# A change to a kernel

A Trainium2 kernel in raw Bass. Each change is traced through the code before it is run; then its result is given, and at the end why.

## The inputs

From the reference program:

~~~python
D_MODEL = 2048
BATCH = 1
SEQ = 256
DEPTH = 1
MOBA_HEADS = 8
MOBA_HEAD_DIM = 128
MOBA_WIDTH = MOBA_HEADS * MOBA_HEAD_DIM
MOBA_BLOCK = 256
MOBA_TOPK = 3
MOBA_Q_CHUNK = 64
PARTIAL_ROPE_DIM = MOBA_HEAD_DIM // 4
MLA_HEADS = 8
MLA_NOPE_DIM = 128
MLA_ROPE_DIM = 64
MLA_V_DIM = 128
MLA_Q_RANK = 512
MLA_KV_RANK = 256
MLA_WIDTH = MLA_HEADS * MLA_V_DIM
MLA_Q_BLOCK = 128
ROPE_THETA = 500000.0
D_FF = -(-8 * D_MODEL // (3 * 256)) * 256
EPS = 1e-6
N_BRANCHES = 2
IN_SIZES = (MOBA_WIDTH, MOBA_WIDTH, MOBA_WIDTH, MLA_Q_RANK, MLA_KV_RANK, MLA_ROPE_DIM, N_BRANCHES * D_MODEL)
IN_COLS = sum(IN_SIZES)
GLA_HEADS = 4
GLA_DK = 128
GLA_DV = 256
GLA_RANK = 16
GLA_TAU = 16.0
GLA_CHUNK = 64
DIFF_HEADS = 4
DIFF_DQK = 128
DIFF_DV = 2 * DIFF_DQK
Q_BLOCK = 128
D_FF_2 = 5632
CONV_W = 3
GLA_QK = GLA_HEADS * GLA_DK
GLA_V = GLA_HEADS * GLA_DV
DIFF_QK = DIFF_HEADS * 2 * DIFF_DQK
DIFF_V = DIFF_HEADS * DIFF_DV
MIX_WIDTH = GLA_V + DIFF_V
IN_COLS_2 = sum(IN_SPLITS)
def setup_inputs(seed=0):
    out = dict(first_inputs(seed))
    for name, value in second_inputs(seed + 1).items():
        if name != "x":
            out[name + "_2"] = value
    return out
def setup_inputs(seed=0):
    import zlib
    import numpy as np
    out = dict(_drawn_inputs(seed))
    spreads = {}
    factors = {'attn_norm': 5.311,
     'q_norm': 8.0,
     'kv_norm': 8.0,
     'b_alpha_2': 2.754,
     'lambda_q1_2': 8.0,
     'conv_b_2': 4.983,
     'ffn_norm': 8.0}
    for name, (base, spread) in spreads.items():
        noise = np.random.default_rng([zlib.crc32(name.encode()), seed]).standard_normal(out[name].shape)
        drawn = base * np.exp(spread * noise) if base else spread * noise
        out[name] = __import__('jax').numpy.asarray(drawn.astype(out[name].dtype))
    for name, factor in factors.items():
        out[name] = (out[name] * factor).astype(out[name].dtype)
    return out
~~~

## The kernel

This version passes the check below. Parts that the changes do not touch are left out, as marked.

~~~python
from contextlib import ExitStack
import numpy as np
import concourse.bass as bass
from concourse import mybir
F32 = mybir.dt.float32
F32R = mybir.dt.float32r
I32 = mybir.dt.int32
ALU = mybir.AluOpType
ACT = mybir.ActivationFunctionType
AX = mybir.AxisListType
ds = bass.ds
P = 128
TT = 2
T = P * TT
W = 512
CK = 2
RING = 4
# ... lines 18 to 22 left out
KD = D // P
DT = D // W
DFF = 5632
KF = DFF // P
# ... lines 27 to 40 left out
GH, GK, GV, GR = 4, 128, 256, 16
# ... lines 42 to 55 left out
A0, E0, H0, B0, R0, M0 = 0, 8192, 22528, 26624, 34816, 47104
END = 53200
V_ATT, V_Q, V_KV, V_FFN, V_FIN, V_PRE2, V_PRE3, V_BAL, V_GLA, V_DIF, V_ROWS = 0, 16, 20, 22, 38, 54, 70, 86, 90, 92, 94
V_CW, V_CB = 94, 94 + 3 * KF
V_ALL = V_CB + KF
S_K = dict(out=(0, 3, 5), ffn=(0, 2, 4, 5), ffn2=(0, 3, 5))
# ... lines 62 to 64 left out
D_RUNS = (D_S, D_S2)
E_AGAIN = (7, 11)
E_FORMS = tuple(sorted(D_S2[:4] + E_AGAIN))
PLACES = ((1, 0, 3, 5, 2, 4), (0, 1, 2, 4, 3, 5))
# ... lines 69 to 74 stand in the diff
        self.no, self.run, self.stage, self.i, self.nk, self.forms = no, run, stage, i, nk, forms
        self.c0, self.g0, self.t0, self.par = c0, g0, t0, t0 % 2
        self.wide = stage in ("out", "ffn", "ffn2")
    def chunk(self, k, h):
        return self.c0 + 2 * k + h
    def set(self, k):
        return self.g0 + self.forms.index(k)
def places(runs):
    slots, prev, turn = [], [], []
    for order, (n, skips) in zip(PLACES, runs):
        at, start = 0, len(slots)
        for c in range(start, start + n):
            at += c in skips
            slot = order[at % 6]
            before = [b for b in range(start, c) if slots[b] == slot]
# ... lines 90 to 97 left out
    def at(self, k):
        if self.per == 0 or (isinstance(self.i, int) and self.i == 0):
            return self.start + k
        return self.i * self.per + (self.start + k)
    def low(self, k):
        return self.start + k + (self.per * self.i if isinstance(self.i, int) else self.per)
class Chain:
    def __init__(self, eng, sem):
        self.eng, self.sem, self.base, self.k = eng, sem, 0, 0
# ... lines 107 to 110 left out
    def end(self, turns):
# ... lines 112 to 136 left out
def two_blocks(nc, a, out):
    ctx = ExitStack()
    with ctx:
# ... lines 140 to 142 left out
        def sem(name):
            return ctx.enter_context(nc.semaphore(name))
        def at(name, word, shape, dt=F32):
            return nc.alloc_sbuf_tensor_at(name, [P] + shape, dt, offset=base + 4 * word)
        xa = [at("xa_hi", A0, [KD, T], F32R), at("xa_lo", A0 + 4096, [KD, T], F32R)]
        xb = [at("xb_hi", B0, [KD, T], F32R), at("xb_lo", B0 + 4096, [KD, T], F32R)]
# ... lines 149 to 151 left out
        ff_hi = at("ff_top_hi", A0 + KF * T, [KF, T], F32R)
        f0 = A0 + KF * T
        xf = at("xf", f0, [3, 2, 4, P], F32R)
        xf_raw = at("xf_raw", f0, [3, 2, 4, P])
        xo = at("xo", M0 + 2048, [1, 2, 4, P], F32R)
        xo_raw = at("xo_raw", M0 + 2048, [1, 2, 4, P])
        tf = at("tf", f0 + 3072, [2, 2, 3, W], F32R)
        tf_raw = at("tf_raw", f0 + 3072, [2, 2, 3, W])
        dsum = at("dsum", f0 + 9216, [TT, W])
        usum = at("usum", f0 + 10240, [TT, W])
        td = at("td", B0, [2, 3, W], F32R)
        td_raw = at("td_raw", B0, [2, 3, W])
# ... lines 164 to 167 left out
        wf = at("wf", R0, [6, 2, CK, W], F32R)
        wf_raw = at("wf_raw", R0, [6, 2, CK, W])
# ... lines 170 to 268 left out
        turned = sem("turned")
        hi_side = sem("hi_side")
        side = sem("side")
        x_in = [sem(f"x_in{j}") for j in range(8)]
# ... lines 273 to 279 stand in the diff
        tile_sum, gate_ok, ff_out = sem("tile_sum"), sem("gate_ok"), sem("ff_out")
        ef_sum, ef_hi, ef_lo = sem("ef_sum"), sem("ef_hi"), sem("ef_lo")
        again_sum, again_hi, again_lo = sem("again_sum"), sem("again_hi"), sem("again_lo")
        a_turned, b_turned, a_in, b_in = sem("a_turned"), sem("b_turned"), sem("a_in"), sem("b_in")
# ... lines 284 to 357 left out
        w_gate, w_up, w_down = rows_of(a["w_gate"]), rows_of(a["w_up"]), rows_of(a["w_down"])
# ... lines 359 to 381 left out
        for run, stages_of in enumerate((("out", "ffn", "down"), ("ffn2", "down2"))):
            tile0 = PH[stages_of[0]][1]
            for stage in stages_of:
                first = F_FIRST if stage == "ffn2" else 0
                for i in range(first, dict(out=DT // 2, ffn=FT, ffn2=FT, down=DT // 2, down2=DT // 2)[stage]):
                    nk, forms = KD // CK, S_K.get(stage)
                    if stage in ("down", "down2"):
                        nk, forms = KF // CK, E_FORMS if stage == "down2" and i else D_RUNS[run]
                    elif i == first:
                        forms = dict(out=O_S, ffn=E_S, ffn2=S_K["ffn2"][1:])[stage]
# ... lines 392 to 398 left out
        out0, out1, f0, f1 = run_b[:4]
        ffn_b = run_b[3:-2]
        d0, d1, e0, e1 = run_b[-2], run_b[-1], run_c[-2], run_c[-1]
# ... lines 402 to 404 left out
        f_slot, f_prev, f_turn = places(((ends[0], skips), (ends[1] - ends[0], ())))
        F_OLD = PH["out"][0]
        F_OLD2 = PH["ffn2"][0] + 2 * F_FIRST * KD // CK
        def last_in(slot, run=0):
            return max(c for c in range(ends[run]) if f_slot[c] == slot) + 1
        def old_use(p, c):
            start = (F_OLD, F_OLD2)[p.run]
            return max(n for n in range(start - RING, start) if n % RING // 2 == f_slot[c] % 2) + 1
# ... lines 413 to 415 left out
        def forms_due(stage, q):
            before = ("out", "ffn", "ffn2").index(stage)
            return sum(len(S_K[s]) for s in ("out", "ffn", "ffn2")[:before]) + q + 1
# ... lines 419 to 421 left out
        def sums_of(p):
            return (dsum, usum) if p.wide else (dsum_d, usum_d)
        def t_set(p, k):
# ... lines 425 to 438 stand in the diff
        def gains(row, n=4):
            return [vec[:, row + q:row + q + 1] for q in range(n)]
        def stages(item):
            return 2 * (item + 1)
        def needs(c, t):
            if c < RING:
                return HALVES.index((t, c // 2)) + 1
            return HALVES.index((1, c // 2)) + 1
# ... lines 447 to 449 left out
        def _(sp):
# ... lines 451 to 454 left out
            def load(n, c, src):
                slot = (n.start + c) % RING
# ... lines 457 to 459 left out
                sp.dma_start(raw[:, slot, :, 0:w], src).then_inc(raw_in[slot], 16)
# ... lines 461 to 501 left out
            def pair_chunks(p):
                for k in range(p.nk):
                    for h in range(2):
                        c = p.chunk(k, h)
                        slot = f_slot[c]
                        if f_prev[c] is not None:
                            sp.wait_ge(f_used, f_prev[c] + 1)
                        else:
                            sp.wait_ge(lo_ready if slot < 2 else chunk_used, old_use(p, c))
                        w, col = {"out": (w_out, (2 * p.i + h) * W), "ffn": ((w_gate, w_up)[h], p.i * W), "down": (w_down, (2 * p.i + h) * W),
                                  "ffn2": (w_f2, h * DFF + p.i * W), "down2": (w_fo2, (2 * p.i + h) * W)}[p.stage]
                        sp.dma_start(wf_raw[:, slot, 1, :, :], w[:, CK * k:CK * k + CK, col:col + W])\
                            .then_inc(f_in[slot], 16)
            for p in run_b:
                pair_chunks(p)
            for c in range(RING):
                slot = (PH["in2a"][0] + c) % RING
                sp.wait_ge(f_used, last_in(slot // 2))
                sp.dma_start(raw[:, slot, :, :], w_in2[:, CK * c:CK * c + CK, 0:W]).then_inc(raw_in[slot], 16)
            plain("in2a", w_in2, 0, KD, 1)
            slot = PH["ga"][0] % RING
            sp.wait_ge(lo_ready, PH["ga"][0] - RING + 1)
            sp.dma_start(raw_ga[:, slot, :, 0:GR], w_in2[:, :, C2["ga"]:C2["ga"] + GR]).then_inc(raw_in[slot], 16)
# ... lines 525 to 544 left out
        def _(pe):
# ... lines 546 to 553 left out
            def tile(n, c0, k, x, tile_no, par, width=W, k0=0, sides=None, hook=None, beside=None):
                for c in range(k // CK):
# ... lines 556 to 561 left out
                    if sides is not None and c % 2 == 0:
                        pe.wait_ge(side, sides + c // 2 + 1)
                    slot = (n.start + c0 + c) % RING
                    pe.wait_ge(lo_ready, n.at(c0 + c + 1))
                    for kk in range(CK):
                        kb = c * CK + kk
                        for t in range(TT):
                            xh = x[0][:, k0 + kb, t * P:(t + 1) * P]
                            xl = x[1][:, k0 + kb, t * P:(t + 1) * P]
                            o = acc[par][:, t, 0:width]
                            wh, wl = hi[:, slot, kk, 0:width], lo[:, slot, kk, 0:width]
# ... lines 573 to 576 left out
            def by_token(n, c0, k, x, tile_no, par, first, halves=None, side_of=None, hook=None, half_done=None):
                last_c = k // CK - 1
                def products(c, t):
                    slot = (n.start + c0 + c) % RING
                    for kk in range(CK):
                        kb = c * CK + kk
                        xh = x[0][:, kb, t * P:(t + 1) * P]
                        xl = x[1][:, kb, t * P:(t + 1) * P]
                        o = acc[par][:, t, :]
                        wh, wl = hi[:, slot, kk, :], lo[:, slot, kk, :]
# ... lines 587 to 590 left out
                def chunk(c, ts, used):
                    if c == 0 and 0 in ts and tile_no.low(0) >= 2:
                        pe.wait_ge(acc_free[par], tile_no.at(0))
                    if hook and (c, ts[0]) in hook:
                        hook[(c, ts[0])]()
                    if 0 in ts:
                        pe.wait_ge(lo_ready, n.at(c0 + c + 1))
                    for t in ts:
                        if side_of is not None:
                            pe.wait_ge(side_of, needs(c, t))
                        last = products(c, t)
                    if used:
                        last.then_inc(chunk_used, 1)
                    return last
# ... lines 605 to 728 left out
            def head_products(c, kk, t):
                kb, slot = c * CK + kk, (n0 + c) % RING
                xh, xl = (xa[j][:, kb, t * P:(t + 1) * P] for j in range(2))
# ... lines 732 to 771 left out
            for j in range(3):
                if j == 1:
                    turn(i0 + 1, stg, 0, blocks=2)
                if j == 0:
                    pe.wait_ge(side, i0 + 1)
                tile(Count(n0), 2 * j, 4, ct, tiles_of(t0 + j), (t0 + j) % 2)
            n0, t0, _, per = PH["ukv"]
            pe.wait_ge(side, i0 + 2)
# ... lines 780 to 804 left out
            for i in pairs(pe, DT):
                n = Count(n0, i, 2 * per)
                if isinstance(i, int):
                    pe.wait_ge(y_done, MH)
                    tile(n, 0, 8, xb, tiles_of(t0), t0 % 2, beside=lambda c: mla_steps(4 * KD // CK + c))
                    pe.wait_ge(y_done, 2 * MH)
                else:
                    tile(n, 0, 8, xb, tiles_of(t0, i, 2), t0 % 2)
                tile(n, per, 8, xb, tiles_of(t0 + 1, i, 2), (t0 + 1) % 2, k0=8,
                     hook=None if isinstance(i, int) else {0: lambda: turn(i + (i0 - 1), stg, 0)})
            i1, i2 = PH["out"][2], PH["ffn"][2]
            bank_p1, bank_q7 = misf[0][:, 0:W], misf[0][:, W:2 * W]
            bank_q5, bank_q6 = misf[1][:, 0:W], misf[1][:, W:2 * W]
            def product(o, x, wh, wl, first, end):
                nc.tensor.matmul(o, x[0], wh, start=first, stop=False)
                nc.tensor.matmul(o, x[0], wl, start=False, stop=False)
                return nc.tensor.matmul(o, x[1], wh, start=False, stop=end)
            def touch(p, name, begun):
                if name in begun:
                    return False
                begun.add(name)
                first = p is runs[p.run][0]
                if name in ("c11", "c21") and not {"c11", "c21"} & (begun - {name}):
                    if first:
                        pe.wait_ge(acc_free[p.par], evictions(p.run, p.par))
                    else:
                        pe.wait_ge(tile_sum, 4 * p.no - 2)
                if name in ("c12", "c22") and not {"c12", "c22"} & (begun - {name}):
                    if first:
                        pe.wait_ge(acc_free[1 - p.par], evictions(p.run, 1 - p.par))
                    else:
                        pe.wait_ge(tile_sum, 4 * p.no)
                turned_out = FT if not p.wide else max(p.i - F_FIRST, 0) if p.stage != "out" else 0
                if name == "p1" and p in (out0, f1):
                    pe.wait_ge(side, i1 if p is out0 else i2)
                if p.no and name == "p1":
                    pe.wait_ge(p1_out, p.no)
                    if p.run and turned_out:
                        pe.wait_ge(a_in, turned_out)
                if p.no and name == "q7":
                    pe.wait_ge(x_ok, p.no)
                if p.no and name == "q5":
                    pe.wait_ge(y_ok, p.no)
                    if turned_out:
                        pe.wait_ge(b_in if p.run else ff_out, turned_out)
                return True
            def operand(p, kb, t):
                x = xa if p.stage == "out" else xb if p.wide else [ff_hi, ff_lo]
                return [x[j][:, kb, t * P:(t + 1) * P] for j in range(2)]
            def forms(p, k):
                if p.wide:
                    return [[x_place(p.stage, S_K[p.stage].index(k))[0][:, j, f, :] for j in range(2)] for f in range(4)]
                if p.run:
                    place = AGAIN_PLACE if p is e1 and k in E_AGAIN else D_S2.index(k)
                    return [[ef4[:, place, j, f, :] for j in range(2)] for f in range(4)]
                return [operand(p, 2 * k, 1)] + [[ef[:, D_S.index(k), j, f, :] for j in range(2)] for f in range(3)]
            def strassen(p, k, begun):
                ca, cb, g = p.chunk(k, 0), p.chunk(k, 1), p.set(k)
                end = k == p.forms[-1]
                late = "c11" not in begun
                sa, sb = f_slot[ca], f_slot[cb]
                b11, b21 = ([wf[:, sa, j, kk, :] for j in range(2)] for kk in range(2))
                t3, b22 = ([wf[:, sb, j, kk, :] for j in range(2)] for kk in range(2))
                tt = t_set(p, k)[0]
                t1, t2, t4 = ([tt[:, j, f, :] for j in range(2)] for f in range(3))
# ... lines 870 to 880 stand in the diff
                    pe.wait_ge(again_lo, E_AGAIN.index(k) + 1)
                if p in (d0, e0):
                    pe.wait_ge(ef_lo, len(D_S) * p.run + D_RUNS[p.run].index(k) + 1)
                product(bank_q7, form[FD], *t3, touch(p, "q7", begun), end)
                if not late:
                    product(c12, form[FG], *b22, False, False).then_inc(f_used, 1)
                pe.wait_ge(t_lo, g + 1)
                product(bank_q5, form[FE], *t1, touch(p, "q5", begun), end)
                product(bank_q6, form[FF_], *t2, touch(p, "q6", begun), end)
                if late:
                    product(c11, a12, *b21, touch(p, "c11", begun), False).then_inc(f_used, 1)
                    product(c12, form[FG], *b22, touch(p, "c12", begun), False).then_inc(f_used, 1)
                product(c21, a22, *t4, touch(p, "c21", begun), False).then_inc(t_used, 1)
            def plain_pair(p, k, begun, between=None):
                end = k == p.nk - 1
                for h, names in enumerate((("c11", "c21"), ("c12", "c22"))):
                    if h and between:
# ... lines 898 to 904 stand in the diff
                            last = product(outs[t], operand(p, 2 * k + kk, t), *w2, touch(p, names[t], begun),
                                           end and kk == 1)
                    last.then_inc(f_used, 1)
            i3 = PH["down"][2]
            def strip(j):
                return hres[:, :, j * W:(j + 1) * W]
            def turn_strip2(p):
                turn(i1 + 2, strip(2), 0)
            for p in run_b:
                begun = set()
                for k in range(p.nk):
                    if p is out0 and k == 1:
                        pe.wait_ge(side, i1 - 1)
                        turn(i1 - 1, stg, 0)
                    if p is out0 and k % 2 == 0:
                        pe.wait_ge(side, i1 - DT + k // 2 + 1)
                    if p is out1 and k == p.nk - 1:
                        pe.wait_ge(y_ok, p.no + 1)
                        for j in range(2):
                            turn(i1 + j, strip(j), j)
                    if p is f0 and k % 2 == 0:
                        pe.wait_ge(side, i1 + k // 2 + 1)
# ... lines 927 to 934 left out
                    if p is d0 and k % 2 == 0:
                        pe.wait_ge(side, i2 + k // 2 + 1)
# ... lines 937 to 953 left out
            for kb in range(KD):
                o = misf[1][0:GR, 0:T]
                wh, wl = (x[:, n1 % RING, kb, 0:GR] for x in (hi_ga, lo_ga))
# ... lines 957 to 968 left out
            def gla_steps(g):
                h = due(g, GLA_FIRST, GLA_PERIOD, 0, GH)
                if h is not None:
                    if h == 0:
                        pe.wait_ge(side, i4)
# ... lines 974 to 1027 left out
            for j in range(NB):
                def beside(c, j=j):
# ... lines 1030 to 1034 left out
                    if j == NB - 1 and c == 7:
                        pe.wait_ge(side, i4 + 1)
                        turn(i4 + 1, o_strips[1], 1)
                tile(Count(n0), j * per, KD, xb, tiles_of(t0 + j), (t0 + j) % 2, beside=beside)
            def last_items(c):
                if c == 3:
                    turn(i4 + 2, o_strips[2], 0)
                if c == 4:
                    pe.wait_ge(side, i4 + 2)
# ... lines 1044 to 1076 left out
            for p in run_c:
                begun = set()
                for k in range(p.nk):
# ... lines 1080 to 1089 left out
                    if p is e0 and k % 2 == 0:
                        pe.wait_ge(side, i6 + k // 2 + 1)
                    if p is e1 and k >= p.nk - 3:
                        continue
                    if k in p.forms:
                        strassen(p, k, begun)
                    else:
                        plain_pair(p, k, begun, between)
            last_three = [(k, h) for k in range(e1.nk - 3, e1.nk) for h in range(2)]
            for t in range(TT):
# ... lines 1100 to 1106 stand in the diff
                                       k == e1.nk - 1 and kk == 1)
                    if k == e1.nk - 1:
                        last.then_inc(down2_part, 1)
        @block.scalar
        def _(act):
# ... lines 1112 to 1114 left out
            def split(n, c, width=W):
                slot = (n.start + c) % RING
                act.wait_ge(raw_in[slot], landed(n, c))
                if n.low(c) >= RING:
                    act.wait_ge(chunk_used, n.at(c - RING + 1))
                nc.scalar.activation(hi[:, slot, :, 0:width], raw[:, slot, :, 0:width], ACT.Copy)\
# ... lines 1121 to 1142 left out
            def half_hi(h, halves, dst, turned_ok, hi_ok, row):
                t, j = halves[h]
                act.wait_ge(turned_ok, h + 1)
                for q in range(4):
                    last = nc.scalar.activation(dst[0][:, 4 * j + q, t * P:(t + 1) * P],
                                                half_bank(h)[:, q * P:(q + 1) * P], ACT.Copy,
                                                scale=vec[:, row + 4 * j + q:row + 4 * j + q + 1])
# ... lines 1150 to 1155 left out
            def x0_hi_block(q):
                return nc.scalar.activation(xa[0][:, q, 0:P], x0_place(q), ACT.Copy,
                                            scale=vec[:, V_ATT + q:V_ATT + q + 1])
            act.wait_ge(c0_in, 16)
            nc.scalar.activation(hi[:, n0 % RING, 0, :], raw[:, n0 % RING, 0, :], ACT.Copy).then_inc(c0_hi, 1)
# ... lines 1161 to 1165 left out
            nc.scalar.activation(hi[:, n0 % RING, 1, :], raw[:, n0 % RING, 1, :], ACT.Copy).then_inc(hi_ready, 1)
# ... lines 1167 to 1192 left out
            def attention_steps(g, first, head0, b, out, diff):
                n = due(g, first, PERIOD, 2, GH)
                if n is not None:
                    for s in range(2):
# ... lines 1197 to 1199 left out
                        nc.scalar.activation(b["qk"][s][:, :, :].rearrange("p a b -> p (a b)"),
                                             misf[s][:, 0:W], ACT.Copy).then_inc(head_qk, 1)
# ... lines 1202 to 1223 left out
            def head_out(n, s, head0=MH):
                nc.scalar.activation(xb[0][:, head0 + 2 * n + s, :], misf[s][:, 0:T], ACT.Copy).then_inc(y_hi, 1)
            def moba_out(n, s):
                head_out(n, s, 0)
            def sigmoid(par, col):
                for t in range(TT):
                    nc.scalar.activation(gates[:, t, col:col + W], acc[par][:, t, :], ACT.Sigmoid,
                                         scale=rs_x[:, t:t + 1]).then_inc(acc_free[par], 1)
# ... lines 1232 to 1254 left out
            for c in range(6):
                if c == LEAD:
# ... lines 1257 to 1261 left out
                    nc.scalar.activation(kr[:, :, :], stg[:, :, KVR:W_CKV], ACT.Copy).then_inc(squares, 1)
# ... lines 1263 to 1283 left out
            for c in range(4 * per):
# ... lines 1285 to 1292 left out
                if c == MLA_FIRST:
                    act.wait_ge(krt_turned, 1)
                    nc.scalar.activation(qrt[:, :, :], mis[0][:, :, :], ACT.Copy)
                    nc.scalar.activation(krt[:, :, :], mis[1][:, 0:2, :], ACT.Copy).then_inc(krt_in, 1)
# ... lines 1297 to 1300 left out
            for i in pairs(act, DT):
                n = Count(n0, i, 2 * per)
                first = isinstance(i, int)
# ... lines 1304 to 1312 left out
            i1, i2 = PH["out"][2], PH["ffn"][2]
            def x_form_hi(stage, q):
                act.wait_ge(xf_sum, forms_due(stage, q))
                x, raw_x = x_place(stage, q)
                nc.scalar.activation(x[:, 0, :, :], raw_x[:, 1, :, :], ACT.Copy).then_inc(xf_hi, 1)
            def h_squares(j):
                act.wait_ge(staged, stages(i1 + j))
# ... lines 1320 to 1323 left out
            def h_hi(j):
                side_hi(i1 + j, xb, 4 * j, gains(V_FFN + 4 * j), pair=j % 2)
            def f_hi_of(p, k, h):
                c = p.chunk(k, h)
                act.wait_ge(f_in[f_slot[c]], 16 * f_turn[c])
# ... lines 1329 to 1340 stand in the diff
                act.wait_ge(tile_sum, 4 * p.no + 2)
                act.wait_ge(rstd_ok, 3)
                for t in range(TT):
                    last = nc.scalar.activation(dsum[:, t, :], dsum[:, t, :], ACT.Silu, scale=rs_h[:, t:t + 1])
                last.then_inc(gate_ok, 1)
            def ff_copy(m):
                act.wait_ge(turned, i2 + m + 1)
                for half in range(2):
                    last = nc.scalar.activation(ff_raw[:, 4 * m + 2 * half:4 * m + 2 * half + 2, :],
                                                mis[1][:, 2 * half:2 * half + 2, :], ACT.Copy)
                last.then_inc(ff_out, 1)
            def ff_split_hi(m, run=0):
                act.wait_ge(ff_out, FT * run + m + 1)
                act.wait_ge(ef_sum, len(D_S) * run + sum(k // 2 <= m for k in D_RUNS[run]))
                nc.scalar.activation(ff_hi[:, 4 * m:4 * m + 4, :], ff_raw[:, 4 * m:4 * m + 4, :], ACT.Copy)\
                    .then_inc(hi_side, 1)
                for q, k in enumerate(D_RUNS[run]):
                    if k // 2 == m:
                        dst, src = (ef4, ef4_raw) if run else (ef, ef_raw)
                        nc.scalar.activation(dst[:, q, 0, :, :], src[:, q, 1, :, :], ACT.Copy).then_inc(ef_hi, 1)
            def p1_copy(p):
                act.wait_ge(t_used, p.set(p.forms[-1]) + 1)
# ... lines 1363 to 1370 left out
                elif p in (out1, f0):
                    act.wait_ge(staged, stages(i1 + 2 * p.no - 2))
                elif p is d1:
                    act.wait_ge(staged, stages(i3 + 1))
                nc.scalar.activation(sums_of(p)[0][:, 0, :], misf[0][:, 0:W], ACT.Copy).then_inc(p1_out, 1)
# ... lines 1376 to 1430 left out
                f_hi_of(f0, k, h)
            h_hi(2)
            f_hi_of(f0, 3, 0)
            h_hi(3)
            f_hi_of(f0, 3, 1)
            f_hi_of(f0, 4, 0)
            x_form_hi("ffn", 0)
            h_squares(2)
            f_hi_of(f0, 4, 1)
            x_form_hi("ffn", 1)
            h_squares(3)
            f_hi_of(f0, 5, 0)
# ... lines 1443 to 1450 left out
            first_chunks(f1)
            f_hi_of(f1, 1, 1)
            f_hi_of(f1, 2, 0)
# ... lines 1454 to 1529 left out
            def gla_steps(g):
# ... lines 1531 to 1549 left out
                for half in range(2):
                    h = due(g, GLA_FIRST, GLA_PERIOD, 5 + half, GH)
                    if h is not None:
# ... lines 1553 to 1555 left out
                        nc.scalar.activation(gx, gx, ACT.Exp, scale=-1.0 / 16.0).then_inc(gl_exp, 1)
# ... lines 1557 to 1560 left out
            def silu(par, col):
                for t in range(TT):
                    nc.scalar.activation(sig[:, t, col:col + W], acc[par][:, t, :], ACT.Silu,
                                         scale=rs_in2[:, t:t + 1]).then_inc(acc_free[par], 1)
            for j in range(NB):
                for c in range(per):
                    if c == LEAD:
                        results(Count(n0), j * per - 1)
                        if j == 0:
                            ev(proj2[:, 0, W:2 * W], (t0 - 1) % 2, rs_in2[:, 0:1])
                            act.wait_ge(scales_turned, 1)
                            nc.scalar.activation(gat[0:GR, :], misf[1][0:GR, W:W + T], ACT.Copy).then_inc(scales_in, 1)
# ... lines 1573 to 1643 left out
            for c in range(2 * per):
# ... lines 1645 to 1653 left out
                if c == per + LEAD:
                    results(n, per - 1)
                    for t in range(TT):
                        nc.scalar.activation(stg[:, t, :], acc[t0 % 2][:, t, :], ACT.Copy,
                                             scale=rs_x3[:, t:t + 1]).then_inc(acc_free[t0 % 2], 1)
# ... lines 1659 to 1675 left out
            def tap(m):
                act.wait_ge(a_in, m + 1)
                for q in range(4):
                    kb = 4 * m + q
                    last = nc.scalar.activation(ff_raw[:, kb, :], a_sb[:, q, :], ACT.Identity,
                                                bias=vec[:, V_CB + kb:V_CB + kb + 1],
                                                scale=vec[:, V_CW + 2 * KF + kb:V_CW + 2 * KF + kb + 1])
# ... lines 1683 to 1777 left out
        def _(dve):
            chain = Chain(dve, dve_chain)
            V = nc.vector
            def split(n, c, width=W):
                slot = (n.start + c) % RING
# ... lines 1783 to 1796 left out
            def side_lo(item, dst, kb, gain=None, pair=0, blocks=4):
# ... lines 1798 to 1807 left out
                last.then_inc(side, 1)
            def results(n, c):
                dve.wait_ge(chunk_used, n.at(c + 1))
            def ev(dst, par, scale, width=W):
                V.tensor_scalar(dst, acc[par][:, 1, 0:width], scale, None, ALU.mult).then_inc(acc_free[par], 1)
# ... lines 1813 to 1937 left out
            def moba_out(n, s):
                V.tensor_tensor(xb[1][:, 2 * n + s, :], misf[s][:, 0:T], xb[0][:, 2 * n + s, :].bitcast(F32),
                                ALU.subtract).then_inc(y_done, 1)
# ... lines 1941 to 2022 left out
            for i in pairs(dve, DT):
                n = Count(n0, i, 2 * per)
                first = isinstance(i, int)
# ... lines 2026 to 2040 left out
            i1, i2 = PH["out"][2], PH["ffn"][2]
            def x_forms(stage, q):
# ... lines 2043 to 2054 left out
                V.tensor_tensor(out[FG], a12, out[FF_], ALU.subtract).then_inc(xf_sum, 1)
            def x_form_lo(stage, q):
                dve.wait_ge(xf_hi, forms_due(stage, q))
                x, raw_x = x_place(stage, q)
                V.tensor_tensor(x[:, 1, :, :], raw_x[:, 1, :, :], x[:, 0, :, :].bitcast(F32), ALU.subtract)\
                    .then_inc(xf_lo, 1)
            def sums(p, k):
                ca, cb, g = p.chunk(k, 0), p.chunk(k, 1), p.set(k)
                sa, sb, tr = f_slot[ca], f_slot[cb], t_set(p, k)[1]
                dve.wait_ge(f_in[sa], 16 * f_turn[ca])
                dve.wait_ge(f_in[sb], 16 * f_turn[cb])
                if not p.wide:
                    dve.wait_ge(t_used, g)
                elif g >= 2:
                    dve.wait_ge(t_used, g - 1)
# ... lines 2070 to 2084 stand in the diff
                dve.wait_ge(t1_ok, g + 1)
                V.tensor_tensor(f2, f1, b22, ALU.add).then_inc(t2_ok, 1)
                dve.wait_ge(t2_ok, g + 1)
                V.tensor_tensor(f4, f2, b21, ALU.add).then_inc(t4_ok, 1)
                yield
            def f_lo_of(p, k, h):
                c = p.chunk(k, h)
                dve.wait_ge(f_hi, c + 1)
                V.tensor_tensor(wf[:, f_slot[c], 1, :, :], wf_raw[:, f_slot[c], 1, :, :],
                                wf[:, f_slot[c], 0, :, :].bitcast(F32), ALU.subtract).then_inc(f_lo, 1)
            def t_lo_of(p, k):
                tt, tr = t_set(p, k)
                dve.wait_ge(t_hi, p.set(k) + 1)
                V.tensor_tensor(tt[:, 1, :, :], tr[:, 1, :, :], tt[:, 0, :, :].bitcast(F32), ALU.subtract)\
                    .then_inc(t_lo, 1)
            def strassen(p, k):
                for _ in sums(p, k):
                    pass
                dve.wait_ge(t4_ok, p.set(k) + 1)
# ... lines 2104 to 2106 left out
            def middle(p):
                du, us = sums_of(p)
                dve.wait_ge(p1_out, p.no + 1)
                V.tensor_tensor(us[:, 0, :], misf[1][:, W:2 * W], du[:, 0, :], ALU.subtract).then_inc(v_ok, 1)
# ... lines 2111 to 2117 left out
            def finish(p):
                du = sums_of(p)[0]
                out = stg if p is e0 else du
                dve.wait_ge(f_used, p.chunk(p.nk - 1, 0) + 1)
# ... lines 2122 to 2127 left out
                V.tensor_tensor(out[:, 1, :], acc[p.par][:, 1, :], du[:, 1, :], ALU.subtract).then_inc(tile_sum, 1)
            def finish_up(p):
                us = sums_of(p)[1]
                out = stg2 if p is e0 else us
                dve.wait_ge(f_used, p.chunk(p.nk - 1, 1) + 1)
# ... lines 2133 to 2150 left out
            def ff_forms(m, run=0):
                for q, k in enumerate(D_RUNS[run]):
                    if k // 2 == m:
# ... lines 2154 to 2163 left out
                        V.tensor_tensor(g, a12, f, ALU.subtract).then_inc(ef_sum, 1)
            def ff_split_lo(m, run=0):
                dve.wait_ge(hi_side, (i2, PH["ffn2"][2])[run] + m + 1)
                V.tensor_tensor(ff_lo[:, 4 * m:4 * m + 4, :], ff_raw[:, 4 * m:4 * m + 4, :],
                                ff_hi[:, 4 * m:4 * m + 4, :].bitcast(F32), ALU.subtract).then_inc(side, 1)
                for q, k in enumerate(D_RUNS[run]):
                    if k // 2 == m:
                        dve.wait_ge(ef_hi, len(D_S) * run + q + 1)
                        dst, src = (ef4, ef4_raw) if run else (ef, ef_raw)
                        V.tensor_tensor(dst[:, q, 1, :, :], src[:, q, 1, :, :], dst[:, q, 0, :, :].bitcast(F32),
                                        ALU.subtract).then_inc(ef_lo, 1)
# ... lines 2175 to 2179 left out
            def to_next(p):
# ... lines 2181 to 2186 left out
                dve.wait_ge(t4_ok, after.set(0) + 1)
# ... lines 2188 to 2247 left out
            dve.wait_ge(side, i1 + 1)
# ... lines 2249 to 2253 left out
            dve.wait_ge(side, i1 + 2)
# ... lines 2255 to 2260 left out
            dve.wait_ge(side, i1 + 3)
# ... lines 2262 to 2271 left out
            for p in ffn_b:
                f_lo_of(p, 1, 1)
                strassen(p, 2)
                gated_up(run_b[p.no - 1])
                f_lo_of(p, 3, 0)
# ... lines 2277 to 2285 stand in the diff
                    to_next(p)
                else:
                    middle_end(p)
# ... lines 2289 to 2359 left out
            V.tensor_tensor(lo_ga[:, n1 % RING, :, 0:GR], raw_ga[:, n1 % RING, :, 0:GR],
                            hi_ga[:, n1 % RING, :, 0:GR].bitcast(F32), ALU.subtract).then_inc(lo_ready, 1)
# ... lines 2362 to 2598 left out
            for p in run_c[:n_ffn]:
# ... lines 2600 to 2617 left out
                if after.wide:
# ... lines 2619 to 2622 left out
                    dve.wait_ge(t4_ok, after.set(0) + 1)
# ... lines 2624 to 2673 left out
            def forms_again(k, used):
# ... lines 2675 to 2684 left out
                V.tensor_tensor(out[FG], a12, out[FF_], ALU.subtract).then_inc(again_sum, 1)
            def forms_again_lo(n):
                dve.wait_ge(again_hi, n)
                V.tensor_tensor(ef4[:, AGAIN_PLACE, 1, :, :], ef4_raw[:, AGAIN_PLACE, 1, :, :],
                                ef4[:, AGAIN_PLACE, 0, :, :].bitcast(F32), ALU.subtract).then_inc(again_lo, 1)
# ... lines 2690 to 2711 left out
            def part_sum(t, h):
                dst, par = (d_sum, u_sum)[h], (e1.par, 1 - e1.par)[h]
                dve.wait_ge(y_ok, e1.no + 1)
                dve.wait_ge(down2_part, 2 * t + h + 1)
                for part, c0, c1 in last_parts[t]:
                    if part == h:
                        V.tensor_tensor(dst[:, t, c0:c1], acc[par][:, t, c0:c1], dst[:, t, c0:c1],
                                        ALU.subtract if t == 1 and h == 0 else ALU.add).then_inc(down2_sum, 1)
# ... lines 2720 to 2753 left out
        def _(pool):
# ... lines 2755 to 2803 left out
            for t in range(TT):
                rotate(qm[:, t, :].rearrange("p (h f) -> p h f", f=NOPE + ROPE)[:, :, NOPE:], t,
                       MH, ROPE // 2, 1, [qr[:, t, :].rearrange("p (h f) -> p h f", f=ROPE)])
# ... lines 2807 to 2820 stand in the diff
                pool.dma_start(lamr[:, k, :], a[name][0].partition_broadcast(P)).then_inc(lam_in, 16)
            chain.step(G_.iota(dbias[:, 0:P], [[-1, P]], base=0, channel_multiplier=1,
                               allow_small_or_imprecise_dtypes=True))
            chain.step(G_.iota(dbias[:, P:384], [[-1, T]], base=P, channel_multiplier=1,
# ... lines 2825 to 2845 left out
            pool.wait_ge(t_used, e1.set(D_S2[1]) + 1)
# ... lines 2847 to 2864 left out
~~~

## The check

Each version is built for the chip and then run in the instruction-level simulator with its race detector on. The run must end, and the outputs must be finite and agree with the reference within bounds. A version can fail by a data race, a semaphore race, a deadlock, NaN or inf, wrong values, a read of memory that it has not written, or a refusal by the build. The simulator fills memory that was never written with NaN and refuses most reads of bytes that still belong to an earlier tile.

## Change 1, to the kernel above

~~~diff
--- before.py
+++ after.py
@@ -69,6 +69,7 @@
 F_FIRST = 1
 O_S = (3, 5)
 E_S = ()
+N_K = 7
 FD, FE, FF_, FG = 0, 1, 2, 3
 class Pair:
     def __init__(self, no, run, stage, i, nk, forms, c0, g0, t0):
@@ -273,7 +274,8 @@
         f_in = [sem(f"f_in{j}") for j in range(6)]
         f_hi, f_lo, f_used = sem("f_hi"), sem("f_lo"), sem("f_used")
         t1_ok, t2_ok, t3_ok, t4_ok = sem("t1_ok"), sem("t2_ok"), sem("t3_ok"), sem("t4_ok")
-        t3_in = [sem(f"t3_in{j}") for j in range(2)]
+        minus_hi = sem("minus_hi")
+        lo_in = [sem(f"lo_in{j}") for j in range(2)]
         t_hi, t_lo, t_used = sem("t_hi"), sem("t_lo"), sem("t_used")
         xf_sum, xf_hi, xf_lo = sem("xf_sum"), sem("xf_hi"), sem("xf_lo")
         p1_out, v_ok, x_ok, u_ok, y_ok = sem("p1_out"), sem("v_ok"), sem("x_ok"), sem("u_ok"), sem("y_ok")
@@ -425,14 +427,13 @@
             if p.wide:
                 return tf[:, p.set(k) % 2], tf_raw[:, p.set(k) % 2]
             return td[:, :], td_raw[:, :]
-        adds = [(p, k) for p in ffn_b for k in p.forms]
-        add_g = [p.set(k) for p, k in adds]
-        def t3_made(p, k):
-            g = p.set(k)
-            if g in add_g:
-                j = add_g.index(g)
-                return t3_in[j % 2], 16 * (j // 2 + 1)
-            return t3_ok, g + 1 - sum(x < g for x in add_g)
+        def by_dma(p, k):
+            return p in ffn_b and k == N_K
+        def lo_made(p, k, h):
+            c = p.chunk(k, h)
+            if by_dma(p, k):
+                return lo_in[h], 16 * (ffn_b.index(p) + 1)
+            return f_lo, c + 1 - sum(q.chunk(N_K, j) < c for q in ffn_b for j in range(2))
         def results_of(p):
             return ((acc[p.par][:, 0, :], acc[p.par][:, 1, :]),
                     (acc[1 - p.par][:, 0, :], acc[1 - p.par][:, 1, :]))
@@ -870,11 +871,11 @@
                 (c11, c21), (c12, c22) = results_of(p)
                 form = forms(p, k)
                 a11, a12, a22 = operand(p, 2 * k, 0), operand(p, 2 * k + 1, 0), operand(p, 2 * k + 1, 1)
-                pe.wait_ge(f_lo, ca + 1)
+                pe.wait_ge(*lo_made(p, k, 0))
                 product(bank_p1, a11, *b11, touch(p, "p1", begun), end)
                 if not late:
                     product(c11, a12, *b21, False, False).then_inc(f_used, 1)
-                pe.wait_ge(f_lo, cb + 1)
+                pe.wait_ge(*lo_made(p, k, 1))
                 if p.wide and p.i <= p.run + 1:
                     pe.wait_ge(xf_lo, forms_due(p.stage, S_K[p.stage].index(k)))
                 if p is e1 and k in E_AGAIN:
@@ -898,7 +899,7 @@
                         between(p)
                     c = p.chunk(k, h)
                     outs = results_of(p)[h]
-                    pe.wait_ge(f_lo, c + 1)
+                    pe.wait_ge(*lo_made(p, k, h))
                     for kk in range(CK):
                         w2 = [wf[:, f_slot[c], j, kk, :] for j in range(2)]
                         for t in range(TT):
@@ -1100,7 +1101,7 @@
                 for k, h in sorted(last_three, key=lambda kh: kh[::-1]) if t else last_three:
                     c = e1.chunk(k, h)
                     if t == 0:
-                        pe.wait_ge(f_lo, c + 1)
+                        pe.wait_ge(*lo_made(e1, k, h))
                     for kk in range(CK):
                         w2 = [wf[:, f_slot[c], j, kk, :] for j in range(2)]
                         last = product(results_of(e1)[h][t], operand(e1, 2 * k + kk, t), *w2, False,
@@ -1329,12 +1330,15 @@
                 if f_prev[c] is None:
                     act.wait_ge(chunk_used, old_use(p, c))
                 if k in p.forms and h == 1:
-                    act.wait_ge(*t3_made(p, k))
+                    act.wait_ge(t3_ok, p.set(k) + 1)
                 nc.scalar.activation(wf[:, f_slot[c], 0, :, :], wf_raw[:, f_slot[c], 1, :, :], ACT.Copy)\
                     .then_inc(f_hi, 1)
+                if by_dma(p, k):
+                    act.wait_ge(f_hi, c + 1)
+                    nc.scalar.activation(wf[:, f_slot[c], 1, :, :], wf_raw[:, f_slot[c], 1, :, :], ACT.Copy, scale=-1.0)\
+                        .then_inc(minus_hi, 1)
             def t_hi_of(p, k):
                 tt, tr = t_set(p, k)
-                act.wait_ge(t1_ok, p.set(k) + 1)
                 act.wait_ge(t4_ok, p.set(k) + 1)
                 nc.scalar.activation(tt[:, 0, :, :], tr[:, 1, :, :], ACT.Copy).then_inc(t_hi, 1)
             def gates_on(p):
@@ -2070,15 +2074,6 @@
                 b11, b21 = (wf_raw[:, sa, 1, kk, :] for kk in range(2))
                 b12, b22 = (wf_raw[:, sb, 1, kk, :] for kk in range(2))
                 f1, f2, f4 = (tr[:, 1, f, :] for f in range(3))
-                if g in add_g:
-                    dve.wait_ge(*t3_made(p, k))
-                    V.tensor_tensor(f2, b11, b12, ALU.add).then_inc(t2_ok, 1)
-                    yield
-                    dve.wait_ge(t2_ok, g + 1)
-                    V.tensor_tensor(f1, f2, b22, ALU.subtract).then_inc(t1_ok, 1)
-                    V.tensor_tensor(f4, f2, b21, ALU.add).then_inc(t4_ok, 1)
-                    yield
-                    return
                 V.tensor_tensor(f1, b11, b12, ALU.add).then_inc(t1_ok, 1)
                 V.tensor_tensor(b12, b12, b22, ALU.add).then_inc(t3_ok, 1)
                 yield
@@ -2277,9 +2272,8 @@
                 f_lo_of(p, 3, 1)
                 strassen(p, 4)
                 strassen(p, 5)
-                for k in (6, 7):
-                    f_lo_of(p, k, 0)
-                    f_lo_of(p, k, 1)
+                f_lo_of(p, 6, 0)
+                f_lo_of(p, 6, 1)
                 middle(p)
                 after = run_b[p.no + 1]
                 if after.stage == "ffn":
@@ -2807,14 +2801,15 @@
             G_.engine_nop().then_inc(roped, 1)
             pool.wait_ge(y_done, 2 * MH)
             pool.dma_start(hres[:, :, :], a["x"][0].rearrange("(t p) n -> p t n", p=P)).then_inc(res_in, 16)
-            for j, (p, k) in enumerate(adds):
-                c = p.chunk(k, 1)
-                slot = f_slot[c]
-                pool.wait_ge(f_in[slot], 16 * f_turn[c])
-                if j >= 2:
-                    pool.wait_ge(t3_in[j % 2], 16 * (j // 2))
-                pool.dma_start(wf_raw[:, slot, 1, 0, :], wf_raw[:, slot, 1, 1, :], accum_op=ALU.add)\
-                    .then_inc(t3_in[j % 2], 16)
+            for i, p in enumerate(ffn_b):
+                for h in range(2):
+                    c = p.chunk(N_K, h)
+                    pool.wait_ge(minus_hi, 2 * i + h + 1)
+                    if i:
+                        pool.wait_ge(lo_in[h], 16 * i)
+                    pool.dma_start(wf[:, f_slot[c], 1, :, :],
+                                   (w_gate, w_up)[h][:, CK * N_K:CK * N_K + CK, p.i * W:(p.i + 1) * W],
+                                   accum_op=ALU.add).then_inc(lo_in[h], 16)
             pool.wait_ge(f_used, F_END)
             pool.dma_start(gfbc[:, :], a["final_norm"].partition_broadcast(P)).then_inc(gbc_in, 16)
             for k, name in enumerate(("lambda_q1_2", "lambda_q2_2", "lambda_k1_2", "lambda_k2_2")):
~~~

### Trace

1. The hunks in order, without judgement.
- `N_K = 7` is new: a chunk-pair index within one tile.
- `t3_in[2]` goes; `minus_hi` and `lo_in[2]` come.
- `adds`, `add_g` and `t3_made` go; `by_dma` and `lo_made` come, giving the semaphore and count for the low half of a chunk.
- PE in `strassen`, `plain_pair` and the last three pairs of `e1` now wait by `lo_made` instead of `f_lo >= c + 1`.
- ACT `f_hi_of` waits for `t3_ok >= set + 1`. For k = 7 of `ffn_b` it adds a second activation writing minus the high part over `wf[:, slot, 1]`. `t_hi_of` loses its `t1_ok` wait.
- DVE `sums` loses the branch for `add_g`; the `ffn_b` loop loses `f_lo_of(p, 7, 0)` and `f_lo_of(p, 7, 1)`.
- Pool drops the SBUF accumulates of b22 onto b12 and issues two DRAM accumulates per `ffn_b` tile onto `wf[:, slot, 1]`.

2. Which tiles? `run_b[:4]` is `out0, out1, f0, f1`, and `ffn_b = run_b[3:-2]` runs from f1 to the last ffn tile. DFF/W = 5632/512 = 11, so ffn_b is i = 1..10, ten tiles. `nk = KD // CK` is 16/2 = 8, so k = 7 is the last pair. S_K for ffn is (0, 2, 4, 5), so k = 7 is never a Strassen pair and its consumer is `plain_pair`. The source columns stop at 11 * 512 = 5632, inside the matrix.

3. Count of `f_lo`. Does `lo_made` match what DVE now increments? In a tile of ffn_b, chunks c0..c0+15 exist, and c0+14 and c0+15 no longer increment. For f1, chunk c0+13 waits for c0+14, since no removed chunk lies below it. For i = 2, the first chunk is c0+16 and two are removed below it: c0+17-2 = c0+15. The increments before it are c0+14 in number, and its own makes c0+15. That agrees. For the down tiles and the second run all 20 are subtracted, uniformly. `e1` is not in ffn_b, so its last three also take `f_lo` minus 20. The f0 tile still produces k = 7 by DVE, and `by_dma` is false there. Closed by `sum(q.chunk(N_K, j) < c ...)`.

4. The ACT pair on one slot. First `wf[.., 0] = Copy(raw 1)`, `f_hi` + 1; then `act.wait_ge(f_hi, c + 1)`; then `wf[.., 1] = Copy(-1 * raw 1)`, `minus_hi` + 1. Can the second write spoil the first's read? The first has completed by the wait, and `f_hi` is raised only here, once per chunk in chunk order as `f_lo_of` relies on. The second reads and writes the same addresses, element for element. Both outputs are F32R, and rounding of -x mirrors rounding of x if it is symmetric about zero, so the second holds -hi. The affine step takes an immediate scale of -1. Does DVE still read this slot? `f_lo_of` for k = 7 is gone from the loop and in the `ffn_b` tiles `sums` never takes k = 7. Closed.

5. The Pool DMAs. For i = 0: h = 0 waits `minus_hi >= 1`, h = 1 waits 2. For i = 4: 9 and 10, with `lo_in[h] >= 64`. For i = 9: 19 and 20, with `lo_in[h] >= 144`. ACT raises minus_hi 20 times, in order f1 h0, f1 h1, and so on. So the destination holds -hi before the accumulate reads it. The Trainium skill's DMA page warns that an accumulate beside another access of the same bytes loses writes: SP's original load finished before ACT (`f_in`), ACT finished (`minus_hi`), and PE waits for `lo_in`. SP's next load into that slot waits `f_used >= f_prev + 1`, raised by PE after its products. Nothing is left unordered.

6. The semaphore `lo_in[h]`. PE waits for 16 * (index + 1). Can two DMAs in flight meet it jointly? DMA i on `lo_in[h]` issues only after `lo_in[h] >= 16 * i`, so one is in flight per semaphore; the partial-count hazard does not arise. PE reads the high half too; its order comes from `f_hi` through ACT, `minus_hi`, Pool and the DMA.

7. Source bytes: `(w_gate, w_up)[h][:, 14:16, p.i*W:(p.i+1)*W]` with CK = 2, k = 7. SP's load uses `w[:, CK*k:CK*k+CK, col:col+W]` with `col = p.i * W`. The same tensor and slice, so -hi + w = lo. Shapes are [128, 2, 512] on both sides.

8. Legality: the destination is F32R and the source is DRAM, presumably fp32, with `accum_op=ALU.add`. The Trainium skill's DMA page gives accumulate and cast both to SWDGE only, and an F32R destination counts as a cast; the issuer is Pool, so both are allowed by engine. Is the source rounded before the add? If so, w would become hi and lo would come out zero, a loss of precision in one eighth of ten tiles' weights. The Trainium skill does not say in which order cast and add happen. If the add is in fp32 and the result is rounded on write, it equals what DVE made. This stays an open risk; no printed line settles it.

9. The removed t3 path. `t3_ok` is now raised by `V.tensor_tensor(b12, b12, b22, ...)` for every set, so `t3_ok >= set + 1` is the plain count and the old subtraction is rightly gone. For `t_hi_of`, t4 is issued after `wait_ge(t2_ok, g+1)`, t2 after `wait_ge(t1_ok, g+1)`, so `t4_ok` implies f1, f2 and f4 done. In the old branch f1 and f4 were issued together. Closed by the chain in `sums`.

10. Could ACT and DVE now lock? `f_hi_of(p, k, 1)` for k = 2, 4, 5 waits for DVE's `sums`, formerly for Pool. DVE reaches `sums(p, 2)` after `f_lo_of(p, 1, 1)`, which needs an earlier ACT chunk only. `sums(p, 5)` comes after `strassen(p, 4)`, which needs `f_hi` of k = 4 and `t_hi` of k = 4. It locks if ACT puts `f_hi_of(p, 5, 1)` ahead of `t_hi_of(p, 4)`; those ACT lines are left out. For set 0 of the next tile, `to_next` makes the sums. The new path still yields twice, as the removed one did, so an interleaved generator has the same number of turns.

11. End of tile: DVE `finish` waits `f_used` of chunk (7, 0), PE waits `lo_in[0]`, Pool waits `minus_hi`, ACT supplies it right after `f_hi` of the same chunk. `middle` waits `p1_out`, which ACT's `p1_copy` gives after `t_used` of k = 5. No cycle shows. Pool's next step, `f_used >= F_END`, comes after all twenty DMAs as it followed the old adds.

12. Weighing. Counts, slots, ordering and source slices all agree. The riskiest new access is the accumulate onto `wf[:, f_slot[c], 1]`: its order is closed by `pool.wait_ge(minus_hi, 2 * i + h + 1)` before it and `pe.wait_ge(*lo_made(p, k, h))` after it. What remains is the F32R accumulate's arithmetic or acceptance, and the unprinted ACT order against DVE. Neither is shown to fail, so the forecast is a pass, with wrong values, a refusal or a deadlock as the residual.

Verdict before the run: it passes the check (chance of passing: 70 in 100).

### Result

The version passed the check. It also gave the right result on a Trainium2 chip.

## Why change 1 passed

A near version read memory that it had not written, or went out of bounds:

~~~text
RuntimeError: Attempt to read data for sbuf tensor wf_73 (id: 30) accessed memory that's potentially conflicting with
  - wf_raw_74 (line 147, 
~~~

From that version to this one (the hunks that bear on the fault; 5 others are left out):

~~~diff
--- before.py
+++ after.py
@@ -1344,6 +1332,10 @@
                 if k in p.forms and h == 1:
                     act.wait_ge(t3_ok, p.set(k) + 1)
-                nc.scalar.activation(wf[:, f_slot[c], 0, :, :], wf_raw[:, f_slot[c], 1, :, :], ACT.Copy,
-                                     scale=-1.0 if by_dma(p, k) else 1.0).then_inc(f_hi, 1)
+                nc.scalar.activation(wf[:, f_slot[c], 0, :, :], wf_raw[:, f_slot[c], 1, :, :], ACT.Copy)\
+                    .then_inc(f_hi, 1)
+                if by_dma(p, k):
+                    act.wait_ge(f_hi, c + 1)
+                    nc.scalar.activation(wf[:, f_slot[c], 1, :, :], wf_raw[:, f_slot[c], 1, :, :], ACT.Copy, scale=-1.0)\
+                        .then_inc(minus_hi, 1)
             def t_hi_of(p, k):
                 tt, tr = t_set(p, k)
@@ -2817,8 +2805,9 @@
                 for h in range(2):
                     c = p.chunk(N_K, h)
-                    pool.wait_ge(f_hi, c + 1)
+                    pool.wait_ge(minus_hi, 2 * i + h + 1)
                     if i:
                         pool.wait_ge(lo_in[h], 16 * i)
-                    pool.dma_start(wf_raw[:, f_slot[c], 1, :, :], wf[:, f_slot[c], 0, :, :].bitcast(F32),
+                    pool.dma_start(wf[:, f_slot[c], 1, :, :],
+                                   (w_gate, w_up)[h][:, CK * N_K:CK * N_K + CK, p.i * W:(p.i + 1) * W],
                                    accum_op=ALU.add).then_inc(lo_in[h], 16)
             pool.wait_ge(f_used, F_END)
~~~

The easiest break was the name under which the low half lies. `wf` and `wf_raw` both start at `R0`, and the matmuls take the low weight from `wf[:, f_slot[c], j, kk, :]` with j = 1.

In the near version Pool accumulated into `wf_raw[:, f_slot[c], 1, :, :]`, and for k = 7 no printed line wrote half 1 under `wf`. Its message refuses a read of `wf_73` because the bytes conflict with `wf_raw_74`; the reader is likely PE in `plain_pair`. The rule comes from the message: bytes last written as `wf_raw` may not be read as `wf`.

Here ACT writes `wf[:, f_slot[c], 1, :, :]` with `scale=-1.0`, and Pool's accumulate targets the same `wf` operand. Its read of the destination and PE's later read both use the writer's name. `pool.wait_ge(minus_hi, 2 * i + h + 1)` puts the minus high half first, and `lo_made` holds PE until `lo_in[h]` reaches 16 per tile. The weights reread from DRAM use the slice SP loaded, so the sum is w - hi. `f_lo` drops by 20 over ten tiles, matching the removed `f_lo_of` calls.

The trace in hindsight. The forecast was right. Steps 4 to 6 carried it: ACT's write, the `minus_hi` wait, one DMA in flight per `lo_in[h]`, and PE's wait. The trace did not ask under which name half 1 is written and read, which is what broke the near version, though it named the riskiest access correctly. Step 8 left the accumulate's rounding open; the result shows the values stay within bounds in the simulator and on a chip, but not the order of cast and add. Step 10's possible lock rested on left-out ACT lines and did not occur.

To carry over. When a DMA or engine write replaces the producer of an SBUF region seen through two overlapping tensors, check that the new writer uses the same tensor name as the later reader, besides the ordering and the semaphore counts.
